# A change to a kernel

A Trainium2 kernel in raw Bass. Each change is traced through the code before it is run; then its result is given, and at the end why.

## The inputs

From the reference program:

~~~python
D_MODEL = 1024
BATCH = 1
SEQ = 512
DEPTH = 1
HEAD_DIM = 128
MIX_WIDTH = D_MODEL
GDN_WIDTH = MIX_WIDTH // 2
RET_WIDTH = MIX_WIDTH - GDN_WIDTH
GDN_HEADS = GDN_WIDTH // HEAD_DIM
RET_HEADS = RET_WIDTH // HEAD_DIM
SHORT_CONV = 4
FFN_CONV = 3
D_FF = ((8 * D_MODEL // 3 + 255) // 256) * 256
CHUNK = 64
RET_ROPE_BASE = 10000.0
EPS = 1e-6
IN_SPLITS = (GDN_WIDTH, GDN_WIDTH, GDN_WIDTH, GDN_WIDTH, GDN_HEADS, GDN_HEADS,
             RET_WIDTH, RET_WIDTH, RET_WIDTH, RET_WIDTH)
IN_COLS = 4 * GDN_WIDTH + 2 * GDN_HEADS + 4 * RET_WIDTH
DEPTH_2 = 2
N_MIXERS = 3
HEAD_DIM_2 = 64
BLOCK = 128
D_FF_2 = 4 * D_MODEL
A_HEADS = D_MODEL // HEAD_DIM_2
A_GROUPS = ((128, 1, 6), (512, 4, 5), (2048, 16, 5))
B_HEADS = D_MODEL // (2 * HEAD_DIM_2)
C_HEADS = D_MODEL // HEAD_DIM_2
C_KV_HEADS = 4
C_GROUP = C_HEADS // C_KV_HEADS
GRID_W = 64
ROPE_THETA = 10000.0
AXIS_ROPE_DIM = HEAD_DIM_2 // 2
NUM_BUCKETS = 32
REL_MAX_DISTANCE = 1024
REL_BIAS_HEADS = A_HEADS
def setup_inputs(seed=0):
    out = dict(first_inputs(seed))
    for name, value in second_inputs(seed + 1).items():
        if name != "x":
            out[name + "_2"] = value
    return out
def setup_inputs(seed=0):
    import zlib
    import numpy as np
    out = dict(_drawn_inputs(seed))
    spreads = {}
    factors = {'gdn_norm_w': 5.841,
     'mlp_norm_w': 3.957,
     'norm_mix_g_2': 4.802,
     'norm_final_g_2': 8.258,
     'b_lambda_2': 5.019,
     'b_subln_g_2': 45.772,
     'norm_mlp_g_2': 3.367}
    for name, (base, spread) in spreads.items():
        noise = np.random.default_rng([zlib.crc32(name.encode()), seed]).standard_normal(out[name].shape)
        drawn = base * np.exp(spread * noise) if base else spread * noise
        out[name] = __import__('jax').numpy.asarray(drawn.astype(out[name].dtype))
    for name, factor in factors.items():
        out[name] = (out[name] * factor).astype(out[name].dtype)
    return out
~~~

## The kernel

This version passes the check below. Parts that the changes do not touch are left out, as marked.

~~~python
import math
from contextlib import ExitStack
import numpy as np
import concourse.bass as bass
from concourse import mybir
F32 = mybir.dt.float32
F32R = mybir.dt.float32r
ALU = mybir.AluOpType
ACT = mybir.ActivationFunctionType
AX_X = mybir.AxisListType.X
P = 128
SEQ = 512
D = 1024
KD = D // P
TOK = SEQ // P
EPS = 1e-6
FAR = 1e30
GDN_HEADS = 4
RET_HEADS = 4
# ... lines 20 to 24 left out
HEADS = 16
HD = 64
BUCKETS = 32
DIFF_HEADS = 8
LAMBDA_INIT = 0.8 - 0.6 * math.exp(-0.3)
GROUPS = ((1, 6), (4, 5), (16, 5))
SIDE = 64
GC = 256
UNIT = KD * GC
def t5_bucket(rel):
    half = BUCKETS // 2
    exact = half // 2
    n = np.abs(rel)
    nf = np.maximum(n, 1).astype(np.float32)
# ... lines 39 to 56 stand in the diff
for _name, _n in CONST_PARTS:
    CONST_AT[_name] = (CONST_COLS, _n)
    CONST_COLS += _n
ALL_COLS = CONST_COLS
for _name, _n in LATE_PARTS:
    CONST_AT[_name] = (ALL_COLS, _n)
    ALL_COLS += _n
FIRST_CONSTS = 3 * P + 1
def shape_constants():
    c = np.zeros((P, ALL_COLS), np.float32)
    def put(name, a):
        at, n = CONST_AT[name]
        c[:, at:at + n] = np.asarray(a, np.float64).reshape(P, n)
    i, j = np.arange(P)[:, None], np.arange(P)[None, :]
    put("ident", i == j)
# ... lines 72 to 81 left out
    put("turn", turn)
    lev = np.zeros((P, LEVELS * P))
    row, pair = i % SIDE, np.arange(SIDE)[None, :]
    lev[:, 0:SIDE] = (row % 2 == 1) & (pair == row - 1)
    lev[:, SIDE:2 * SIDE] = row == pair
    for n in range(1, LEVELS - 1):
        q = np.arange(SIDE // 2)[None, :]
        lev[:, P + (n - 1) * SIDE // 2:P + n * SIDE // 2] = row >> n == 2 * (q >> n)
    put("levels", lev)
    angle = np.repeat(1.0 / (np.float32(10000.0) ** np.linspace(0.0, 1.0, P // 2, dtype=np.float32)), 2)
    phase = angle[:, None].astype(np.float32) * np.arange(SEQ, dtype=np.float32)[None, :]
    put("cos", np.cos(phase.astype(np.float64)))
    put("sin", np.sin(phase.astype(np.float64)))
    gap = np.arange(SEQ)[None, :] - np.arange(P)[:, None]
    dec = np.zeros((P, RET_HEADS, SEQ))
# ... lines 97 to 112 stand in the diff
    put("fold_mask", np.concatenate([i % 4 == k, i // 32 == k], 1))
    put("eps", np.full((P, 1), EPS))
    return c
NEAR_STARTS = ((0, 64), (-64, 64), (-64, 0))
# ... lines 117 to 122 left out
PAR_N = 0
# ... lines 124 to 128 left out
PART_OF = [next(i for i, (a, b) in enumerate(PARTS_IN) if a <= f < b) for f in range(KD)]
LAST_IN = len(PARTS_IN) - 1
def laid_out(inputs):
    x = inputs["x"][0].T.reshape(KD, P, SEQ)
    rows = [inputs[n].reshape(-1, P) for n in ("gdn_conv_w", "attn_norm_w", "mlp_norm_w", "final_norm_w", "norm_mix_g_2",
# ... lines 134 to 144 stand in the diff
    def __init__(self, weights, kt, upg, cols, step, iters):
        self.laid = len(weights.shape) == 4
# ... lines 147 to 149 left out
        self.u0, self.g0 = Projection.units, Projection.groups
        Projection.units += self.per * iters
        Projection.groups += len(cols) * iters
        self.norm = False
def build(nc, t, out):
# ... lines 155 to 158 left out
    def sb(name, shape, dt=F32):
        return ctx.enter_context(nc.sbuf_tensor(name, shape, dt))
# ... lines 161 to 163 left out
    with ctx:
        hT = sb("hT", [P, KD, SEQ])
        raw = sb("raw", [P, 2, UNIT])
        w_hi = sb("w_hi", [P, 2, UNIT], F32R)
        w_lo = sb("w_lo", [P, 2, UNIT], F32R)
        consts = sb("consts", [P, CONST_COLS])
        par = sb("par", [P, PAR_N])
        ffn_w = sb("ffn_w", [P, FFN_CONV_ROWS])
        scratch = sb("scratch", [P, KD, SEQ])
# ... lines 173 to 179 stand in the diff
            at, n = CONST_AT[name]
            v = consts[:, at:at + n]
            return v
        ident, upper, ones = const("ident"), const("upper"), const("ones")
        mean_head, mean_model = const("mean_head"), const("mean_model")
        eps = const("eps")
        def par_col(name, n=0):
            return par[:, PAR_AT[name] + n:PAR_AT[name] + n + 1]
        def tiles_of(v):
            return [v[:, k, :] for k in range(v.shape[1])]
        _, x_rows = region(("x_behind", [P, KD, SEQ], F32), ("x_rows", [P, TOK, D], F32))
# ... lines 191 to 194 left out
            ("g_A", [P, TOK, 4, P], F32), ("g_kd", [P, TOK, 4, P], F32), ("g_X", [P, TOK, 4, P], F32), ("g_rp", [P, TOK, SEQ], F32),
            ("proj", [P, 32, SEQ], F32), ("g_u", [P, 4, P], F32), ("g_S", [P, 4, P], F32), ("g_small", [P, 14, 16], F32))
# ... lines 197 to 204 stand in the diff
            ("a_pT", [P, 4, SEQ], F32))
        spent = CONST_AT["turn"][0]
        a_vn = consts[:, spent:spent + 15 * P].rearrange("p (c d) -> p c d", c=5)
        a_vc = consts[:, spent + 15 * P:spent + 27 * P].rearrange("p (c d) -> p c d", c=4)
# ... lines 209 to 219 stand in the diff
        MIX_ORDER = tuple(range(8))
        ATT_HI, ATT_LO = tiles_of(ff_hi)[8:16], tiles_of(ff_lo)[0:8]
        N_HI, N_LO, FF_HI, FF_LO = (tiles_of(v) for v in (n_hi, n_lo, ff_hi, ff_lo))
        a_cls = scratch[:, 0:2, :].rearrange("p a s -> p (a s)")[:, 0:5 * P].rearrange("p (h k) -> p h k", h=5)
        a_far = scratch[:, 1:3, :].rearrange("p a s -> p (a s)")[:, P:6 * P].rearrange("p (h k) -> p h k", h=5)
# ... lines 225 to 230 left out
        b_s = scratch[:, :, :].rearrange("p (a j) s -> p a j s", j=2)
        g_eR = scratch[:, 0:4, :].rearrange("p c (h d) -> p c h d", h=4)
        g_T, g_Y = (scratch[:, 2 * i:2 * i + 2, :].rearrange("p a (c h d) -> p (a c) h d", c=2, h=4) for i in range(2))
        HALVES = (slice(0, SIDE), slice(SIDE, P))
# ... lines 235 to 239 left out
        r_model, r_head = r_cols[:, 0:TOK], r_cols[:, TOK:TOK + 8 * TOK]
# ... lines 241 to 256 left out
        norm_sq, norm_six, norm_two, norm_r, norm_hi, norm_lo = (
            sem(n) for n in ("norm_sq", "norm_six", "norm_two", "norm_r", "norm_hi", "norm_lo"))
# ... lines 259 to 263 left out
        def at(name):
            if name not in stages:
                stages[name] = sem(name)
            return stages[name]
        w_in, w_out = t["w_units"], t["w_out"][0]
        w_up, w_down = t["w_up"][0], t["w_down"][0]
# ... lines 270 to 279 left out
        UNIT_KINDS = (((0, 0), (1, 0), (2, 0), (0, 1), (1, 1), (2, 1), (0, 2), (1, 2), (0, 3), (1, 3), (2, 2), (2, 3)),
                      ((0, 0), (1, 0), (2, 0), (0, 1), (1, 1), (2, 1), (0, 2), (1, 2), (0, 3), (1, 3), (2, 2), (2, 3)))
        p_qkvs, p_o, p_in, p_dn = [], [], [], []
# ... lines 283 to 292 left out
        for ph in residual_from.values():
            ph.norm = True
        p_qkv = p_qkvs[1]
# ... lines 296 to 301 left out
        A_KEYS = [((1, 4, 7, 9)[tile // 2], tile % 2 == 1) for tile, _ in A_PAIRS]
# ... lines 303 to 305 left out
        A_TURNED = {56: 0, 63: 1, 66: 2, 82: 3, 90: 4, 97: 5, 110: 6, 142: 7, 147: 8, 187: 9}
        A_VALUES = {58: 0, 67: 1, 82: 2, 88: 3, 106: 4, 122: 5, 123: 6, 185: 7, 187: 8}
        A_STAGED = {51: (0, 0), 52: (0, 1), 57: (0, 2), 97: (1, 0), 99: (1, 1), 103: (1, 2), 178: (2, 0), 179: (2, 1),
                    181: (2, 2), 186: (3, 0)}
        A_HIGH = {19: 1, 26: 2, 43: 3, 63: 4, 83: 5, 90: 6, 113: 7, 132: 8, 148: 9, 167: 10, 170: 11}
        A_LOW = {32: 2, 58: 3, 69: 4, 86: 5, 100: 6, 118: 7, 130: 8, 144: 9, 175: 10, 179: 11}
        A_IN_PLACE = {29: 0, 44: 1}
        A_GROUPS = {176: 0}
        A_SPREAD = {179: 0}
# ... lines 315 to 365 left out
        AFTER_KS = {1: [("rv", c) for c in range(TOK)], 2: [("ro", 0)], 3: [("ro", 1)]}
# ... lines 367 to 373 stand in the diff
            ring += [(name, c) for c in range(TOK)]
        ring += [("rot", n) for n in range(4)]
        ring += [("A0", c) for c in range(TOK)]
        for n in range(1, LEVELS):
            ring += [("P", n, c) for c in range(TOK)] + LEVEL_BESIDE.get(n, []) + [("Z", n, c) for c in range(TOK)]
            if n < LEVELS - 1:
                ring += [("T", n, c) for c in range(TOK)]
        for c in range(TOK):
            ring += ([("ks", c)] if c else []) + AFTER_KS.get(c, []) + [("u", c)] + [("rs", c, j) for j in range(TOK)]
            ring += ([("ds", c)] if c < TOK - 1 else []) + [("o", c)]
        ring += [("ro", 2), ("ro", 3), ("rms", 0)] + [("rms_b", n) for n in range(4)] + [("rms", 1)]
        ring += [("rms_b", n) for n in range(4, 8)]
        ring += norm_ring(1)
        ring += [("norm", 2), ("norm_b", 2), ("norm_b", 3)]
# ... lines 388 to 425 left out
        def ring_slot(key):
            i, before = ring_place[key]
            return bank[i], ring_free[i], before
        def ring_group(pe, key):
            b, free, before = ring_slot(key)
            if before:
                pe.wait_ge(free, before)
            return b
        def ring_filled(ins):
            ins.then_inc(ring_ready, 1)
        def ring_read(eng, key):
            b, free, before = ring_slot(key)
            eng.wait_ge(ring_ready, ring_at[key] + 1)
            return b
        def ring_done(eng, ins, key):
            b, free, before = ring_slot(key)
            ins.then_inc(free, 1)
            eng.wait_ge(free, before + 1)
# ... lines 444 to 457 left out
        def own_dve(dve, ins):
            own(dve, ins, d_own)
# ... lines 460 to 467 left out
        PARTS = ((0, 4), (4, 6), (6, 8))
        NORM = {n: i for i, n in enumerate((0, 1, 2, 4, 5, 6, 7))}
        ADDED = {n: i for i, n in enumerate((0, 1, 4, 5, 6, 7))}
# ... lines 471 to 473 left out
        def done(eng, ins, what, value):
            ins.then_inc(what, 1)
            eng.wait_ge(what, value)
# ... lines 477 to 479 left out
        ab = g_small[:, 12:14, :].rearrange("p a (c e) -> p (a c) e", e=8)
# ... lines 481 to 484 left out
        def over(v, n):
            return v.unsqueeze(1).broadcast_to([v.shape[0], n, v.shape[1]])
# ... lines 487 to 495 left out
        def weight_loads(sp, ph):
            def round_(it, first):
                for j in range(1 if first else 0, ph.per):
                    g, q = divmod(j, ph.upg)
                    if not first or j >= 2:
                        sp.wait_ge(lo_ready, it * ph.per + ph.u0 + j - 1)
# ... lines 502 to 528 left out
        def _(sp):
# ... lines 530 to 539 left out
        def level_rows(n):
            at0 = P + (n - 1) * SIDE // 2
            return const("levels")[:, at0:at0 + SIDE // 2]
        def mixer_pool(pool):
# ... lines 544 to 555 left out
            pool.wait_ge(w_used, p_ret[3].u0 + 2)
# ... lines 557 to 566 left out
            pool.wait_ge(ring_ready, ring_at[("ro", RET_HEADS - 1)] + 1)
            pool.dma_start(hT[:, 0:4, :], t["x_tiles"][:, 0:4, :]).then_inc(at("x_loaded_again"), 16)
        table = t["bias_table"]
        def shifts(row, at0, n):
            return bass.AP(tensor=table.tensor, offset=row * RB_COLS + at0, ap=[[1, P], [1, n]])
        def norm_pool(pool, n):
            two, i = scratch[:, 0:2, :], ADDED[n]
            pool.wait_ge(norm_sq, 3 * NORM[n] + 1)
            done(pool, pool.tensor_tensor(two, two, scratch[:, 2:4, :], ALU.add), at("norm_four"), i + 1)
            pool.wait_ge(norm_sq, 3 * NORM[n] + 2)
            done(pool, pool.tensor_tensor(two, two, scratch[:, 4:6, :], ALU.add), at("norm_pairs"), i + 1)
            pool.tensor_tensor(scratch[:, 0, :], scratch[:, 0, :], scratch[:, 1, :], ALU.add).then_inc(norm_six, 1)
        def shifts_of(row, rows, at0, n):
# ... lines 580 to 602 stand in the diff
            for h in range(DIFF_HEADS):
                if h >= 2:
                    ring_taken(pool, ("bs", 4 * (h - 2) + 3, 1))
                for j in range(2):
                    pool.dma_start(b_bias[:, h % 2, j, :], shifts(2 * h + j, RB1, 896)).then_inc(at("b_bias%d" % (h % 2)), 16)
        @block.gpsimd
        def _(pool):
            pool.wait_ge(w_loaded[1], 16)
# ... lines 611 to 620 stand in the diff
            norm_pool(pool, 1)
            pool.wait_ge(at("bias_stored"), 16)
# ... lines 623 to 633 left out
        def project(pe, ph, hi, lo, tiles_ready=None, norm=None, pairs_ready=None, order=range(KD), between=None, begun=0):
            def three(j, g, tile, k, src, start, final):
                return products(proj_bank[2 * g + tile], j, tile, k, hi[src], lo[src], start, final)
            def round_(it, by_tile):
                for g in range(2):
                    pe.wait_ge(bank_free, it * 2 + ph.g0 + g + 1)
                    for q in range(ph.upg):
                        j = g * ph.upg + q
                        first = by_tile and ph.u0 + j == 0
# ... lines 643 to 647 left out
                        else:
                            pe.wait_ge(lo_ready, it * ph.per + ph.u0 + j + 1)
# ... lines 650 to 683 left out
                        if by_tile and j == 0 and norm:
                            norm_sums(pe, norm)
# ... lines 686 to 693 left out
            elif ph.iters > begin:
                with pe.Fori(begin, ph.iters) as it:
                    round_(it, False)
        def norm_sums(pe, n):
# ... lines 698 to 725 stand in the diff
            b = ring_group(pe, key)
            for k, n in enumerate(tiles):
                ins = one_head_sums(pe, b, k, squares(n), ready, n, weight)
            ring_filled(ins)
# ... lines 730 to 734 left out
        def four_transposes(pe, key, src):
            b = ring_group(pe, key)
            for i in range(4):
                ins = nc.tensor.transpose(b[:, i * P:(i + 1) * P], src(i), ident)
            ring_filled(ins)
# ... lines 740 to 904 left out
        def output(pe, ph, unit, k, hi, lo, ready):
            if k == 0:
                pe.wait_ge(bank_free, ph.g0 + unit + 1)
                pe.wait_ge(lo_ready, ph.u0 + unit + 1)
# ... lines 909 to 918 left out
        def keys(v, group, part):
# ... lines 920 to 932 left out
        def layer_a_tensor(pe):
            ph = p_qkvs[0]
            for step in range(A_STEPS):
                u, tile, k = step // (2 * KD), step // KD % 2, step % KD
                attention_a_parts(pe, step)
                if step % (2 * KD) == 0:
                    pe.wait_ge(lo_ready, ph.u0 + u + 1)
# ... lines 940 to 945 left out
                elif k == 0:
                    if u <= 2:
                        pe.wait_ge(bank_free, ph.g0 + u + 1)
                    elif tile == 0:
                        pe.wait_ge(at("a_tile0"), u)
                    else:
                        pe.wait_ge(bank_free, ph.g0 + u + 2)
# ... lines 953 to 961 stand in the diff
            for unit, k in A_OUT:
                if (unit, k) == (0, 1):
                    values_staged(pe, 3, 1)
                elif (unit, k) == (1, 0):
# ... lines 966 to 970 left out
                elif (unit, k) == (0, 2):
                    shares_spread(pe, 2)
                elif (unit, k) == (0, 3):
                    weighted_values(pe, 10)
            project(pe, p_o[0], ATT_HI, ATT_LO, begun=1)
        def attention_a_parts(pe, step):
            if step in A_SCORES:
# ... lines 978 to 980 left out
                if second:
                    pe.wait_ge(bank_free, p_qkvs[0].g0 + u + 3)
# ... lines 983 to 1013 left out
        def values_staged(pe, r, part):
            if part == 0:
                pe.wait_ge(*((at("a_tile0"), 12) if r == 3 else (bank_free, p_qkvs[0].g0 + (2, 5, 10)[r] + 3)))
# ... lines 1017 to 1020 left out
        def weighted_values(pe, n):
# ... lines 1022 to 1028 left out
            for k, (i, c) in enumerate(a_parts(n)):
                for e, (group, hh) in enumerate(a_heads(n)):
                    v, first = ((a_vn, 0), (a_vc, 6), (a_vb, 10))[group]
                    cols = (2 * tile + e - first) * HD
                    near = group == 0
# ... lines 1034 to 1040 left out
        def layer_b_tensor(pe):
            ph = p_qkv
            for step in range(B_STEPS):
                u, tile, k = step // (2 * KD), step // KD % 2, step % KD
                attention_b_parts(pe, step)
                if step % (2 * KD) == 0:
                    pe.wait_ge(lo_ready, ph.u0 + u + 1)
# ... lines 1048 to 1099 left out
        def output_b(pe, unit, k):
            ph = p_o[1]
            if k == 0:
                pe.wait_ge(lo_ready, ph.u0 + unit + 1)
# ... lines 1104 to 1148 left out
        def head_values(pe, head, chunks):
# ... lines 1150 to 1156 left out
            if chunks[-1] == TOK - 1:
                ring_filled(ins)
        @block.tensor
        def _(pe):
            project(pe, p_conv, N_HI, N_LO, (norm_lo, 0), 0)
            pe.wait_ge(at("ab_lo"), 1)
            b = ring_group(pe, ("ab",))
            for k in range(KD):
                nc.tensor.matmul(b[0:16, :], ab_both[:, k, :], n_hi[:, k, :], start=k == 0, stop=False)
                ins = nc.tensor.matmul(b[0:8, :], ab_hi[:, k, :], n_lo[:, k, :], start=False, stop=k == KD - 1)
            ring_filled(ins)
# ... lines 1168 to 1174 stand in the diff
                for c in range(TOK):
# ... lines 1176 to 1181 stand in the diff
            decay_rows(pe)
            project(pe, p_ret[0], N_HI, N_LO, between=lambda: unit_lengths(pe, 0))
# ... lines 1184 to 1203 left out
            pe.wait_ge(norm_two, ADDED[7] + 1)
# ... lines 1205 to 1207 left out
            pe.wait_ge(norm_sq, 3 * NORM[7] + 4)
# ... lines 1209 to 1214 left out
        def split_hi(act, v0, s, it=0, per=0):
            act.wait_ge(w_loaded[s], it * (8 * per) + 16 * (v0 // 2 + 1))
            if v0 >= 2:
                act.wait_ge(w_used, it * per + v0 - 1)
            act.activation(w_hi[:, s, :], raw[:, s, :], ACT.Copy).then_inc(hi_ready, 1)
            act.wait_ge(hi_ready, it * per + v0 + 1)
        def split_lo(dve, v0, s, it=0, per=0):
            dve.wait_ge(hi_ready, it * per + v0 + 1)
            dve.tensor_tensor(w_lo[:, s, :], raw[:, s, :], w_hi[:, s, :].bitcast(F32), ALU.subtract).then_inc(lo_ready, 1)
            dve.wait_ge(lo_ready, it * per + v0 + 1)
# ... lines 1225 to 1251 left out
        def rounds(eng, ph, mine, own_per, split, group, early=None, between=None, leave=False):
# ... lines 1253 to 1273 left out
        def group_tile(eng, ph, it, g, tile):
            if tile == 0:
                eng.wait_ge(tile0_ready, it * 2 + ph.g0 + g + 1)
            else:
                eng.wait_ge(w_used, it * ph.per + ph.u0 + (g + 1) * ph.upg)
# ... lines 1279 to 1287 left out
        def input_weight(n, f):
            if n == 2:
                return both_w[:, f:f + 1]
            name, w0 = {0: ("attn_norm", 0), 1: ("mlp_norm", 0), 4: ("mlp_g", 0), 5: ("mix_g", KD), 6: ("mlp_g", KD)}[n]
# ... lines 1292 to 1295 left out
        def norm_scalar(act, n):
            ph = residual_from.get(n)
            if ph:
                own_splits(act, ph, split_hi)
            if n == 0:
                first_inputs_scalar(act)
            for part, (a, b) in enumerate(PARTS) if n else ():
                if part == 1:
                    next_split(act, n, split_hi, 0)
# ... lines 1305 to 1312 left out
            own_act(act, act.activation(act_mark[:, :], eps, ACT.Sqrt))
            if n:
                next_split(act, n, split_hi, 1)
            if n == 2:
                ring_taken(act, ("norm", 2))
                done(act, act.activation(r_cols[:, 0:2 * TOK], r_cols[:, 0:2 * TOK], ACT.Sqrt), at("two_roots"), 1)
                return
            b = ring_read(act, ("norm", n))
            ring_done(act, act.activation(r_model, b[:, 0:TOK], ACT.Sqrt, bias=eps), ("norm", n))
        def first_inputs_scalar(act):
# ... lines 1323 to 1325 left out
            for i, (f, end) in enumerate(PARTS_IN):
                high(f)
                first_split_hi(act, i)
                if end > f + 1:
# ... lines 1330 to 1362 left out
        def last_norm_vector(dve):
# ... lines 1364 to 1372 left out
            for f in (6, 7):
# ... lines 1374 to 1380 left out
                if f == 6:
                    dve.wait_ge(norm_six, ADDED[7] + 1)
                    dve.wait_ge(norm_sq, 3 * NORM[7] + 3)
                    done(dve, dve.tensor_tensor(scratch[:, 0, :], scratch[:, 0, :], scratch[:, 6, :], ALU.add), norm_two, ADDED[7] + 1)
            b = ring_read(dve, ("norm", 7))
            ring_done(dve, dve.tensor_reduce(r_model, b[:, 0:2 * TOK].rearrange("p (x c) -> p c x", x=2), AX_X, ALU.add), ("norm", 7))
# ... lines 1387 to 1393 left out
        def norm_vector(dve, n):
# ... lines 1395 to 1397 left out
            if ph:
                own_splits(dve, ph, split_lo)
            if n:
                low(*PARTS[0])
                residual_group(dve, ph, ph.iters - 1, 0)
                low(*PARTS[1])
                next_split(dve, n, split_lo, 0)
                residual_group(dve, ph, ph.iters - 1, 1)
                low(*PARTS[2])
            else:
                first_inputs_vector(dve)
                two = scratch[:, 0:2, :]
                dve.wait_ge(norm_sq, 1)
                done(dve, dve.tensor_tensor(two, two, scratch[:, 2:4, :], ALU.add), at("norm_four"), 1)
                dve.wait_ge(norm_sq, 2)
# ... lines 1413 to 1434 stand in the diff
            b = ring_read(dve, ("norm_b", 3))
# ... lines 1436 to 1445 left out
        rn2 = scratch[:, 6:8, :]
# ... lines 1447 to 1715 left out
        def _(act):
            act.dma_start(par[:, :], t["params"]).then_inc(params_loaded, 16)
# ... lines 1718 to 1750 left out
            act.wait_ge(at("weights_multiplied"), 1)
# ... lines 1752 to 1760 left out
            act.wait_ge(norm_r, NORM[7] + 1)
# ... lines 1762 to 1797 left out
            ring_done(dve, dve.tensor_copy(ab_rows, b[0:16, :]), ("ab",))
        def gate_inputs(dve):
            b = ring_read(dve, ("ab_turned",))
            ring_done(dve, dve.tensor_reduce(ab, b[:, 0:64].rearrange("p (c w e) -> p c e w", w=2, e=8), AX_X, ALU.add), ("ab_turned",))
# ... lines 1802 to 1815 left out
            ring_done(dve, dve.tensor_copy(g_small[:, 5:7, :].rearrange("p a c -> p (a c)"), b[:, 0:32]), ("gc",))
# ... lines 1817 to 1853 left out
        def turned_vector(dve, tiles, add=True):
# ... lines 1855 to 1957 left out
        def copies(dve, ph, tile0, between=None, leave=False, after=None):
# ... lines 1959 to 1996 left out
        def layer_a_vector(dve):
            ph = p_qkvs[0]
            def taken_tile(u, tile):
                kind, r = UNIT_KINDS[0][u]
                if tile == 0:
                    dve.wait_ge(tile0_ready, ph.g0 + u + 1)
                else:
                    dve.wait_ge(w_used, ph.u0 + u + 1)
# ... lines 2005 to 2012 left out
                src, roots = (bass.AP(tensor=v.tensor, offset=v.offset + (SEQ - 1 if kind else 0), ap=[v.ap[0]] + turn)
                              for v in (src, roots))
                if kind:
# ... lines 2016 to 2025 left out
            def scores(n):
# ... lines 2027 to 2034 stand in the diff
                    b = ring_read(dve, ("s", n, e))
                    for k, i in enumerate(tiles):
                        if group == 0:
                            bias = a_near[:, hh, 0 if i == 0 else 2 if i == TOK - 1 else 1, :]
                        else:
                            bias = (a_cls, a_far)[group - 1][:, hh, :]
                        ins = dve.tensor_tensor_reduce(a_s[:, 2 * (n % 2) + e, k * w:(k + 1) * w], b[:, k * w:(k + 1) * w], bias, 1.0,
                                                       -FAR, ALU.add, ALU.max, accum_out=stat_m[:, group, i, hh:hh + 1])
# ... lines 2043 to 2069 left out
                own_dve(dve, dve.tensor_tensor(groups, groups, const("one_of_heads").unsqueeze(2).broadcast_to([P, 3, 4]), ALU.mult))
# ... lines 2071 to 2091 left out
            def scaled(n):
                ring_taken(dve, ("pv", n))
                for g, rows, last in (((0, slice(0, P), n == 2),) if n < 3 else ((1, slice(0, P), False),) if n < 5 else
# ... lines 2095 to 2098 left out
                    if last:
                        own_dve(dve, ins)
# ... lines 2101 to 2109 left out
            for step in range(A_STEPS):
                u, off = divmod(step, 2 * KD)
                if u == 1 and off == 0:
                    own_dve(dve, dve.memset(a_stat[:, 0:72], -FAR))
                    own_dve(dve, dve.memset(a_stat[:, 72:144], 1.0))
                    taken_tile(0, 0)
                    split_lo(dve, ph.u0 + 2, 0)
                    taken_tile(0, 1)
                elif u and off % KD == 0:
                    taken_tile((step - 1) // (2 * KD), 1 - off // KD)
                if step in A_SCORED:
# ... lines 2121 to 2144 left out
        def layer_b_vector(dve):
            ph = p_qkv
            sums, neg_lam, sub = b_small[:, 40:42], b_small[:, 42:43], b_small[:, 43:44]
            def taken_tile(u, tile):
                kind, r = UNIT_KINDS[1][u]
                if tile == 0:
                    dve.wait_ge(tile0_ready, ph.g0 + u + 1)
                else:
                    dve.wait_ge(w_used, ph.u0 + u + 1)
# ... lines 2154 to 2251 left out
        def _(dve):
            done(dve, dve.memset(b_mark[:, :], 0.0), marks_ready, 1)
            dve.memset(g_S[:, :, :], 0.0).then_inc(bank_free, 2)
            dve.memset(g_u[:, :, :], 0.0).then_inc(ff_lo_ready, 1)
            dve.wait_ge(bank_free, 2)
# ... lines 2257 to 2265 stand in the diff
            def scaled(it, g):
                for tile in range(2):
# ... lines 2268 to 2273 left out
            def conv(it, g):
                for tile in range(2):
                    n = 2 * g + tile
                    dve.wait_ge(at("conv_y"), it * 4 + n + 1)
                    for back in (1, 2, 3):
                        w = par[:, bass.ds(it * 4 + PAR_AT["gdn_conv"] + (3 - back) * 12 + n, 1)]
                        y = proj[:, bass.ds(it * 4 + n, 1), back:SEQ]
                        ins = dve.scalar_tensor_tensor(y, taken[:, n, 0:SEQ - back].unsqueeze(1), w, y, ALU.mult, ALU.add)
                        if back < 3 or tile == 0:
                            own_dve(dve, ins)
                done(dve, ins, at("conv_done"), it * 2 + g + 1)
# ... lines 2285 to 2297 stand in the diff
            copies(dve, p_ret[0], 16, lambda: length_reciprocals(dve, 0))
            length_reciprocals(dve, 1)
# ... lines 2300 to 2323 left out
            for c in range(TOK):
                b = ring_read(dve, ("y", TOK + c))
                ring_done(dve, dve.tensor_scalar(x_rows[:, c, SEQ:2 * SEQ], b[:, :], r_model[:, c:c + 1], None, ALU.mult), ("y", TOK + c))
def kernel(**inputs):
# ... lines 2328 to 2332 left out
    arrays = {f"in_{n}": _np.ascontiguousarray(inputs[n]) for n in INPUTS}
    arrays.update({f"in_{n}": _np.ascontiguousarray(a) for n, a in laid_out(inputs).items()})
# ... lines 2335 to 2337 left out
    for name, a in arrays.items():
        tensors[name[3:]] = nc.dram_tensor(name, a.shape, _mybir.dt.from_np(a.dtype), kind="ExternalInput").ap()
    tensors["bias_table"] = nc.dram_tensor("bias_table", (HEADS, RB_COLS), _mybir.dt.float32, kind="Internal").ap()
# ... lines 2341 to 2345 stand in the diff
~~~

## The check

Each version is built for the chip and then run in the instruction-level simulator with its race detector on. The run must end, and the outputs must be finite and agree with the reference within bounds. A version can fail by a data race, a semaphore race, a deadlock, NaN or inf, wrong values, a read of memory that it has not written, or a refusal by the build. The simulator fills memory that was never written with NaN and refuses most reads of bytes that still belong to an earlier tile.

## Change 1, to the kernel above

~~~diff
--- before.py
+++ after.py
@@ -39,18 +39,31 @@
     large = exact + (np.log(nf / np.float32(exact)) / np.float32(math.log(1024 / exact))
                      * np.float32(half - exact)).astype(np.int32)
     return np.where(rel > 0, half, 0) + np.where(n < exact, n, np.minimum(large, half - 1))
-RB1, RB4, RB_COLS = 0, 1024, 1536
+RB1, RB4, RBN, RB_COLS = 0, 1024, 1280, 1664
+RB_PARTS = ((0, 512), (512, 1024), (1024, 1536), (1536, 1664))
+MASKS = 3
 def bias_one_hot():
     rel = np.zeros(RB_COLS, np.int64)
     rel[RB1:RB1 + 1023] = 511 - np.arange(1023)
     rel[RB4:RB4 + 255] = 4 * (127 - np.arange(255))
-    return (t5_bucket(rel)[None, :] == np.arange(BUCKETS)[:, None]).astype(np.float32)
+    rel[RBN:RBN + 383] = 191 - np.arange(383)
+    masks = np.zeros((MASKS, RB_COLS))
+    masks[0, RBN:RBN + 383] = np.where(np.abs(191 - np.arange(383)) <= SIDE, 0.0, -FAR)
+    apart = 127 - np.arange(255)
+    masks[1, RB4:RB4 + 255] = np.where(np.abs(apart) <= SIDE, 0.0, -FAR)
+    masks[2, RB4:RB4 + 255] = np.where(apart % 4 == 0, 0.0, -FAR)
+    hot = t5_bucket(rel)[None, :] == np.arange(BUCKETS)[:, None]
+    return np.concatenate([hot, masks], 0).astype(np.float32)
+def bias_weights(rel_bias):
+    first = np.cumsum([0] + [n for _, n in GROUPS])
+    heads = np.arange(HEADS)[None, :]
+    takes = (heads >= first[:3, None]) & (heads < first[1:, None])
+    return np.concatenate([rel_bias.reshape(BUCKETS, HEADS), takes.astype(rel_bias.dtype)], 0)
 MIXER_RING = ("kt", "vt", "A0", "P", "Z", "T", "ks", "u", "o", "ds", "rv", "rs", "ro")
 LEVELS = 7
 CONST_PARTS = [("ident", P), ("mean_model", P), ("ones", P), ("eps", 1), ("upper", P), ("mean_head", P), ("far_upper", P),
                ("far_lower", P), ("turn", P), ("levels", LEVELS * P), ("cos", SEQ), ("sin", SEQ),
-               ("ret_decay", RET_HEADS * SEQ), ("mask_near", 3 * 2 * P), ("mask_class", P), ("mask_far", P),
-               ("one_of_heads", 3)]
+               ("ret_decay", RET_HEADS * SEQ), ("one_of_heads", 3)]
 LATE_PARTS = [("fold", P), ("fold_mask", 2 * TOK)]
 CONST_AT = {}
 CONST_COLS = 0
@@ -97,16 +110,6 @@
     for h in range(RET_HEADS):
         dec[:, h] = np.where(gap >= 0, (1.0 - 2.0 ** (-5.0 - h)) ** np.maximum(gap, 0), 0.0) * P ** -0.5
     put("ret_decay", dec)
-    near = np.zeros((P, 3, 2, P))
-    for kind, deltas in enumerate(NEAR_STARTS):
-        for half, delta in enumerate(deltas):
-            rel = delta + 127 - j - i
-            near[:, kind, half] = np.where(np.abs(rel) <= SIDE, 0.0, -FAR)
-    near[:, 0, 1, 64:] = -FAR
-    near[:, 2, 1, 64:] = -FAR
-    put("mask_near", near)
-    put("mask_class", np.where(np.abs(127 - j - i) <= SIDE, 0.0, -FAR))
-    put("mask_far", np.where((127 - j - i) % 4 == 0, 0.0, -FAR))
     put("one_of_heads", np.ones((P, 1)) * np.array([1.0 / n for _, n in GROUPS]))
     put("fold", i % 32 == j // 4)
     k = np.arange(TOK)[None, :]
@@ -134,11 +137,12 @@
                                                "norm_mlp_g_2", "norm_final_g_2", "gdn_norm_w", "b_subln_g_2")]
     rows += [np.repeat(inputs[n].reshape(-1, 1), P, 1) for n in ("gdn_a_log", "gdn_dt_bias")]
     taps = inputs["mlp_conv_w"].reshape(FFN_CONV_ROWS, P)
-    w_in = inputs["w_in"][0]
+    w_in, rel_bias = inputs["w_in"][0], bias_weights(inputs["rel_bias_2"])
     w_units = np.concatenate([w_in[:, :2048], w_in[:, 2056:]], 1).reshape(KD, P, -1, GC)
     w_ab = w_in[:, 2048:2056].reshape(KD, P, 8)
     return {"x_tiles": x.transpose(1, 0, 2), "params": np.concatenate(rows, 0).T, "ffn_taps": taps.T,
-            "w_units": w_units.transpose(1, 2, 0, 3), "w_ab": w_ab.transpose(1, 0, 2)}
+            "w_units": w_units.transpose(1, 2, 0, 3), "w_ab": w_ab.transpose(1, 0, 2),
+            "bias_weights": rel_bias}
 class Projection:
     units = 0
     groups = 0
@@ -173,7 +177,7 @@
         rstd = sb("rstd", [P, SEQ])
         r_cols = sb("r_cols", [P, TOK + 8 * TOK])
         both_w = sb("both_w", [P, KD])
-        two_sums = sb("two_sums", [P, KD, 2])
+        two_sums = sb("two_sums", [P, KD])
         b_mark = sb("b_mark", [P, 2])
         act_mark = sb("act_mark", [P, 1])
         def const(name, shape=None):
@@ -197,8 +201,8 @@
         g_m, g_dT = (hT[:, 4 * i:4 * i + 4, :].rearrange("p c (h d) -> p c h d", h=4) for i in range(2))
         _, ab_raw, ab_both, one_hot, rel_bias, bias_rows = region(
             ("early_behind", [P, (2 * KD + 24) * SEQ], F32), ("ab_raw", [P, KD, 8], F32), ("ab_both", [P, KD, 16], F32R),
-            ("one_hot", [BUCKETS, RB_COLS], F32),
-            ("rel_bias", [BUCKETS, HEADS], F32), ("bias_rows", [HEADS, RB_COLS], F32))
+            ("one_hot", [BUCKETS + MASKS, RB_COLS], F32),
+            ("rel_bias", [BUCKETS + MASKS, HEADS], F32), ("bias_rows", [HEADS, RB_COLS], F32))
         _, a_q, a_k, a_near, a_vb, a_stage, a_pT = region(
             ("a_behind", [P, 2 * KD * SEQ], F32), ("a_q", [P, KD, SEQ], F32), ("a_k", [P, KD, SEQ], F32),
             ("a_near", [P, 6, 3, 2 * P], F32), ("a_vb", [P, 4, 3 * P], F32), ("a_stage", [P, 2, SEQ], F32),
@@ -209,11 +213,12 @@
         a_fold = consts[:, spent + 27 * P:spent + 28 * P]
         a_stat = consts[:, spent + 28 * P:spent + 28 * P + 344]
         a_s = scratch[:, 4:8, :]
+        weighted_sq = a_stage[:, 0, :]
         _, b_q, b_k, b_v, b_bias, b_stage, b_lam, b_small = region(
             ("n_behind", [P, 2 * KD * SEQ], F32), ("b_q", [P, KD, SEQ], F32), ("b_k", [P, KD, SEQ], F32),
             ("b_v", [P, DIFF_HEADS, TOK, P], F32), ("b_bias", [P, 2, 2, 896], F32), ("b_stage", [P, 2, SEQ], F32),
             ("b_lam", [P, 4, HD], F32), ("b_small", [P, 48], F32))
-        late = CONST_AT["levels"][0]
+        late = spent
         b_at = consts[:, late:late + 8 * SEQ].rearrange("p (h k s) -> p h k s", h=2, k=TOK)
         MIX_HI = [ff_hi[:, 4 + n, :] for n in range(4)] + [ff_lo[:, 8 + n, :] for n in range(4)]
         MIX_LO = [ff_hi[:, 8 + n, :] for n in range(4)] + [ff_lo[:, 4 + n, :] for n in range(4)]
@@ -367,7 +372,7 @@
         def norm_ring(n):
             return [("norm", n), ("norm_b", n)]
         ring = []
-        ring += norm_ring(0) + [("ab",), ("bias", 0), ("bias", 1), ("ab_turned",), ("bias", 2), ("gc",)]
+        ring += norm_ring(0) + [("ab",), ("bias", 0), ("bias", 1), ("ab_turned",), ("bias", 2), ("bias", 3), ("gc",)]
         ring += [("R", c) for c in range(TOK)]
         ring += [("l2", 0), ("l2", 1)] + [("l2_b", n) for n in range(8)]
         for name in ("gram", "qk"):
@@ -580,23 +585,19 @@
             return bass.AP(tensor=table.tensor, offset=row * RB_COLS + at0, ap=[[1, P], [RB_COLS, rows], [1, n]])
         def attention_a_pool(pool):
             group_left(pool, p_down[1], 3)
+            for n, kind in enumerate((0, 2)):
+                done(pool, pool.memset(a_near[:, :, kind, P + SIDE:2 * P], -FAR), at("a_edges"), n + 1)
             for kind in range(3):
                 for half in range(2):
-                    d = NEAR_STARTS[kind][half]
-                    pool.dma_start(a_near[:, :, kind, half * P:half * P + P], shifts_of(0, 6, RB1 + 384 - d, P)).then_inc(at("a_bias"), 16)
-            pool.wait_ge(at("a_bias"), 16 * 6)
-            near = a_near[:, :, :, :].rearrange("p h k c -> p h (k c)")
-            for n, v in enumerate((near[:, 0:2], near[:, 2:6])):
-                done(pool, pool.tensor_tensor(v, v, over(const("mask_near"), v.shape[1]), ALU.add), at("a_masked"), n + 1)
+                    at0 = RBN + SIDE - NEAR_STARTS[kind][half]
+                    keys = P if kind == 1 or half == 0 else SIDE
+                    pool.dma_start(a_near[:, :, kind, half * P:half * P + keys], shifts_of(0, 6, at0, keys)).then_inc(at("a_bias"), 16)
             ring_taken(pool, ("norm", 2))
             pool.dma_start(a_cls, shifts_of(6, 5, RB4, P)).then_inc(at("a_bias"), 16)
             pool.dma_start(a_far, shifts_of(11, 5, RB4, P)).then_inc(at("a_bias"), 16)
             for name, dst in (("fold", a_fold), ("fold_mask", fold_mask)):
                 c0, n = CONST_AT[name]
                 pool.dma_start(dst, t["consts"][:, c0:c0 + n]).then_inc(at("fold_loaded"), 16)
-            pool.wait_ge(at("a_bias"), 16 * (6 + 2))
-            for n, (v, m) in enumerate(((a_cls, "mask_class"), (a_far, "mask_far"))):
-                done(pool, pool.tensor_tensor(v, v, over(const(m), 5), ALU.add), at("a_masked"), n + 3)
         def attention_b_pool(pool):
             group_left(pool, p_dn[1], 3)
             pool.dma_start(b_lam[:, :, :], t["b_lambda_2"][0].partition_broadcast(P)).then_inc(at("lam_loaded"), 16)
@@ -611,10 +612,10 @@
             pool.dma_start(ab_raw[:, :, :], t["w_ab"]).then_inc(ab_loaded, 16)
             pool.wait_ge(w_loaded[0], 32)
             pool.dma_start(one_hot[:, :], t["one_hot"]).then_inc(at("bias_in"), 16)
-            pool.dma_start(rel_bias[:, :], t["rel_bias_2"]).then_inc(at("bias_in"), 16)
+            pool.dma_start(rel_bias[:, :], t["bias_weights"]).then_inc(at("bias_in"), 16)
             pool.dma_start(consts[:, FIRST_CONSTS:CONST_COLS], t["consts"][:, FIRST_CONSTS:CONST_COLS]).then_inc(rest_loaded, 16)
             pool.dma_start(ffn_w[:, :], t["ffn_taps"]).then_inc(at("ffn_taps_loaded"), 16)
-            for n in range(RB_COLS // SEQ):
+            for n in range(len(RB_PARTS)):
                 ring_taken(pool, ("bias", n))
             pool.dma_start(t["bias_table"], bias_rows[:, :]).then_inc(at("bias_stored"), 16)
             mixer_pool(pool)
@@ -698,28 +699,23 @@
             b = ring_group(pe, ("norm", n))
             if n == 0:
                 pe.wait_ge(consts_loaded, 16)
-            pe.wait_ge(norm_six, ADDED[n] + 1)
             pe.wait_ge(norm_two, ADDED[n] + 1)
             for c in range(TOK):
-                for f in (0, 6):
-                    ins = nc.tensor.matmul(b[:, c:c + 1], scratch[:, f, c * P:(c + 1) * P], mean_model[:, 0:1],
-                                           start=f == 0, stop=f == 6)
+                ins = nc.tensor.matmul(b[:, c:c + 1], scratch[:, 0, c * P:(c + 1) * P], mean_model[:, 0:1], start=True, stop=True)
             ring_filled(ins)
         def norm_spread(pe, n):
             pe.wait_ge(norm_r, NORM[n] + 1)
             spread(pe, ("norm_b", n), r_model, 0)
             if n == 2:
                 spread(pe, ("norm_b", 3), r_head, 0)
-        def two_sums_of(pe, c):
-            b = ring_slot(("norm", 2))[0]
-            if c == 0:
-                ring_group(pe, ("norm", 2))
-                pe.wait_ge(norm_sq, 3 * NORM[2] + 3)
-            for f in range(KD):
-                ins = nc.tensor.matmul(b[:, 2 * c:2 * c + 2], scratch[:, f, c * P:(c + 1) * P], two_sums[:, f, :],
-                                       start=f == 0, stop=f == KD - 1)
-            if c == TOK - 1:
-                ring_filled(ins)
+        def two_sums_of(pe):
+            b = ring_group(pe, ("norm", 2))
+            pe.wait_ge(at("two_summed"), 1)
+            for c in range(TOK):
+                nc.tensor.matmul(b[:, c:c + 1], scratch[:, 0, c * P:(c + 1) * P], mean_model[:, 0:1], start=True, stop=True)
+                ins = nc.tensor.matmul(b[:, TOK + c:TOK + c + 1], weighted_sq[:, c * P:(c + 1) * P], mean_model[:, 0:1],
+                                       start=True, stop=True)
+            ring_filled(ins)
         def spread(pe, key, r, n):
             four_transposes(pe, key, lambda c: r[:, 4 * n + c:4 * n + c + 1].broadcast_to([P, P]))
         def head_sums(pe, key, squares, ready, tiles, weight):
@@ -953,9 +949,9 @@
                 ins = products(proj_bank[2 * (u == 1) + tile], u, tile, k, N_HI[k], N_LO[k], k == 0, k == KD - 1)
                 if k == KD - 1:
                     ins.then_inc(w_used if tile else tile0_ready, 1)
-                if u == 1 and tile == 0 and k % 2 == 1:
-                    two_sums_of(pe, k // 2)
-                elif u == 1 and (tile, k) == (1, 1):
+                if u == 1 and (tile, k) == (0, 5):
+                    two_sums_of(pe)
+                elif u == 1 and (tile, k) == (0, 7):
                     norm_spread(pe, 2)
             shares_turned(pe, 10)
             pe.wait_ge(bank_free, ph.g0 + 11 + 3)
@@ -1168,7 +1164,8 @@
             pe.wait_ge(at("bias_in"), 32)
             def bias_products(n):
                 b = ring_group(pe, ("bias", n))
-                ring_filled(nc.tensor.matmul(b[0:HEADS, :], rel_bias[:, :], one_hot[:, n * SEQ:(n + 1) * SEQ], start=True, stop=True))
+                c0, c1 = RB_PARTS[n]
+                ring_filled(nc.tensor.matmul(b[0:HEADS, 0:c1 - c0], rel_bias[:, :], one_hot[:, c0:c1], start=True, stop=True))
             def gates_turned():
                 b = ring_group(pe, ("ab_turned",))
                 ring_taken(pe, ("ab",))
@@ -1176,6 +1173,7 @@
                     ins = nc.tensor.transpose(b[:, 16 * c:16 * c + 16], ab_rows[:, c * P:(c + 1) * P], ident[0:16, 0:16])
                 ring_filled(ins)
                 bias_products(2)
+                bias_products(3)
             bias_products(0)
             bias_products(1)
             project(pe, p_gate, N_HI, N_LO, between=gates_turned)
@@ -1413,22 +1411,37 @@
                 done(dve, dve.tensor_tensor(two, two, scratch[:, 4:6, :], ALU.add), at("norm_pairs"), 1)
                 done(dve, dve.tensor_tensor(scratch[:, 0, :], scratch[:, 0, :], scratch[:, 1, :], ALU.add), norm_six, 1)
             if n == 2:
+                two_sums_vector(dve)
                 next_split(dve, n, split_lo, 1)
                 two_norms_vector(dve)
                 return
             dve.wait_ge(norm_sq, 3 * NORM[n] + 3)
-            done(dve, dve.tensor_tensor(scratch[:, 6, :], scratch[:, 6, :], scratch[:, 7, :], ALU.add), norm_two, ADDED[n] + 1)
+            own_dve(dve, dve.tensor_tensor(scratch[:, 6, :], scratch[:, 6, :], scratch[:, 7, :], ALU.add))
+            dve.wait_ge(norm_six, ADDED[n] + 1)
+            done(dve, dve.tensor_tensor(scratch[:, 0, :], scratch[:, 0, :], scratch[:, 6, :], ALU.add), norm_two, ADDED[n] + 1)
             if n:
                 next_split(dve, n, split_lo, 1)
             ring_taken(dve, ("norm", n))
             done(dve, dve.reciprocal(r_model, r_model), norm_r, NORM[n] + 1)
             b = ring_read(dve, ("norm_b", n))
             ring_done(dve, dve.tensor_copy(rstd[:, :], b[:, :]), ("norm_b", n))
+        def two_sums_vector(dve):
+            dve.wait_ge(norm_sq, 3 * NORM[2] + 3)
+            dve.wait_ge(at("weights_multiplied"), 1)
+            for f in range(KD):
+                if f == 0:
+                    ins = dve.tensor_scalar(weighted_sq, scratch[:, f, :], two_sums[:, f:f + 1], None, ALU.mult)
+                else:
+                    ins = dve.scalar_tensor_tensor(weighted_sq, scratch[:, f, :], two_sums[:, f:f + 1], weighted_sq, ALU.mult, ALU.add)
+                own_dve(dve, ins)
+            two = scratch[:, 0:2, :]
+            for f in (2, 4, 6):
+                own_dve(dve, dve.tensor_tensor(two, two, scratch[:, f:f + 2, :], ALU.add))
+            done(dve, dve.tensor_tensor(scratch[:, 0, :], scratch[:, 0, :], scratch[:, 1, :], ALU.add), at("two_summed"), 1)
         def two_norms_vector(dve):
             b = ring_read(dve, ("norm", 2))
-            mean = b[:, 0:2 * TOK].rearrange("p (c n) -> p n c", n=2)
-            own_dve(dve, dve.tensor_scalar(r_model, mean[:, 0, :], EPS, None, ALU.add))
-            ring_done(dve, dve.scalar_tensor_tensor(r_head[:, 0:TOK], r_model, EPS, mean[:, 1, :], ALU.mult, ALU.add), ("norm", 2))
+            own_dve(dve, dve.tensor_scalar(r_model, b[:, 0:TOK], EPS, None, ALU.add))
+            ring_done(dve, dve.scalar_tensor_tensor(r_head[:, 0:TOK], r_model, EPS, b[:, TOK:2 * TOK], ALU.mult, ALU.add), ("norm", 2))
             dve.wait_ge(at("two_roots"), 1)
             r = r_cols[:, 0:2 * TOK]
             done(dve, dve.reciprocal(r, r), norm_r, NORM[2] + 1)
@@ -2027,8 +2040,11 @@
                 tile, tiles = A_PAIRS[n]
                 nt = len(tiles)
                 w = SEQ // nt
-                if n in (0, 2, 6, 8):
-                    dve.wait_ge(at("a_masked"), {0: 1, 2: 2, 6: 3, 8: 4}[n])
+                if n == 0:
+                    dve.wait_ge(at("a_edges"), 2)
+                    dve.wait_ge(at("a_bias"), 16 * 6)
+                elif n == 6:
+                    dve.wait_ge(at("a_bias"), 16 * (6 + 2))
                 if n >= 2:
                     dve.wait_ge(ring_ready, ring_at[("pt", n - 2, 1)] + 1)
                 for e, (group, hh) in enumerate(a_heads(n)):
@@ -2257,9 +2273,7 @@
             dve.wait_ge(params_loaded, 16)
             norm_vector(dve, 0)
             w0, w1 = PAR_AT["final_norm"], PAR_AT["mix_g"]
-            own_dve(dve, dve.memset(two_sums[:, :, 0], 1.0 / D))
-            own_dve(dve, dve.scalar_tensor_tensor(two_sums[:, :, 1], par[:, w0:w0 + KD], 1.0 / D, par[:, w0:w0 + KD],
-                                                  ALU.mult, ALU.mult))
+            own_dve(dve, dve.tensor_tensor(two_sums[:, :], par[:, w0:w0 + KD], par[:, w0:w0 + KD], ALU.mult))
             done(dve, dve.tensor_tensor(both_w[:, :], par[:, w0:w0 + KD], par[:, w1:w1 + KD], ALU.mult), at("weights_multiplied"), 1)
             dve.wait_ge(at("ab_hi"), 1)
             done(dve, dve.tensor_tensor(ab_lo, ab_raw[:, :, :], ab_hi.bitcast(F32), ALU.subtract), at("ab_lo"), 1)
@@ -2285,13 +2299,14 @@
             rounds(dve, p_conv, d_own, 10, split_lo, conv, scaled)
             gate_rows(dve)
             def bias_taken(n):
-                b = ring_read(dve, ("bias", n))
-                ring_done(dve, dve.tensor_copy(bias_rows[:, n * SEQ:(n + 1) * SEQ], b[0:HEADS, :]), ("bias", n))
+                b, (c0, c1) = ring_read(dve, ("bias", n)), RB_PARTS[n]
+                ring_done(dve, dve.tensor_copy(bias_rows[:, c0:c1], b[0:HEADS, 0:c1 - c0]), ("bias", n))
             bias_taken(0)
             bias_taken(1)
             def gates():
                 gate_inputs(dve)
                 bias_taken(2)
+                bias_taken(3)
                 gates_vector(dve)
             copies(dve, p_gate, 12, gates, after=lambda: decay_sums(dve))
             decays_vector(dve)
@@ -2341,5 +2356,5 @@
     out = nc.dram_tensor("out_0", (1, SEQ, D), _mybir.dt.float32, kind="ExternalOutput").ap()
     build(nc, tensors, out)
     return _run(nc, [arrays], core_ids=[0]).results[0]["out_0"]
-INPUTS = ["w_out", "w_up", "w_down", "rel_bias_2",
+INPUTS = ["w_out", "w_up", "w_down",
           "a_w_qkv_2", "a_w_o_2", "b_w_qkv_2", "b_lambda_2", "b_w_o_2", "mlp_w_in_2", "mlp_w_out_2"]
~~~

### Trace

**Step 1. The hunks in order.**
- Table constants: `RBN = 1280`, `RB_COLS` from 1536 to 1664, `RB_PARTS`, three mask rows in the one-hot, `bias_weights`. The three mask constants leave `CONST_PARTS`.
- `shape_constants`: the mask `put` calls go. `laid_out` adds `bias_weights`.
- `two_sums` becomes `[P, KD]`. `one_hot` and `rel_bias` get 35 rows. `weighted_sq = a_stage[:, 0, :]`. `late = spent`.
- Ring: `("bias", 3)` is added before `("gc",)`.
- `attention_a_pool`: memsets counted by `a_edges`, six DMAs into `a_near`, no Pool waits on `a_bias`, no mask adds.
- Pool start: `t["bias_weights"]` is loaded, with four bias ring waits.
- PE: `norm_sums` reads slot 0 only, `two_sums_of` runs once and waits `two_summed`, `bias_products` uses `RB_PARTS`.
- DVE: `norm_two` now follows the 0+6 add. `two_sums_vector` is new, `two_norms_vector` has a new column layout, `scores` waits `a_edges` and `a_bias`, and `two_sums` and `bias_taken` change.
- `INPUTS` drops `rel_bias_2`.

**Step 2. Do the table indices reproduce the old bias and mask?** `at0 = RBN + SIDE - d`; at partition p and key j the offset into the near part is 64 - d + p + j, so rel = 191 - that = 127 + d - p - j, the old formula. For d = -64 the largest offset is 128 + 127 + 127 = 382, inside 383. For d = 64 it starts at 0. Kinds 0 and 2 load only 64 keys in half 1, and the memset fills `P + SIDE:2 * P` with -FAR, where the old mask had -FAR. `RB4` parts hold masks 1 and 2, and `takes` gives row 0 to heads 0-5, row 1 to 6-10, row 2 to 11-15. Columns of `RB1` have zero masks, so layer B sees plain bias. 0 times -1e30 is finite. The values agree.

**Step 3. Bias matmuls and ring.** Widths are 512, 512, 512, 128, each within a 2 KiB bank. The contraction is 35 rows on both operands. PE issues ab_turned, bias 2, bias 3 inside `gates_turned`; DVE takes them in that order in `gates`, before gc. The last row copy covers 1536:1664, so `bias_rows` is fully written before the Pool store, which waits for all four. The ring's bank count is left out; DVE consumes bias 0 and 1 before it enters `gates`, so no cycle appears.

**Step 4. Do the early buffers grow into something live?** Early end was 20480+64+128+1536+16+1536 = 23760 words, now 20480+64+128+1664+16+1664 = 24016. In 512-word tiles both ends lie in tile 46. The layer A region reaches 8192+8192+4608+1536+1024+2048 = 25600, so if the regions share one arena the space is there. The region code is left out.

**Step 5. Constants.** From `turn` the columns are 128+896+512+512+2048 = 4096, then `one_of_heads`. The `a_*` views end at 28·128+344 = 3928 < 4096, so `one_of_heads` survives. `b_at` at the new `late` spans exactly 4096 columns and ends where `one_of_heads` begins, inside `consts`. The added first 128 columns were `a_vn` space, dead by layer B.

**Step 6. The ordinary norm.** For n = 0 DVE itself brings `norm_six` to 1 and then waits 1. For the others Pool increments it after `norm_sq` values 1 and 2, both below the value 3 that DVE has already waited for. DVE adds 6+7, then 0+6, and increments `norm_two`; PE waits `norm_two` and reads slot 0. Nothing printed makes Pool need the split that DVE does afterwards. In norm 7 the 0+6 add was already there.

**Step 7. The double norm.** `two_sums` is w squared, and `mean_model` supplies 1/D. DVE reads all eight squares into `weighted_sq` before it changes them, each op closed by `own_dve`. The fold 2, 4, 6 into `two`, then 0+1, gives the full sum. PE at u=1, k=5 waits `two_summed`; columns 0:4 and 4:8 match the reads. Each matmul has start and stop on its own column, so cleared bits harm nothing.

Is `a_stage` live then? DVE has passed `residual_group` for the last group, which waits for the last `w_used`, so p_down no longer reads that memory. The first value tile is u = 2, taken after a `tile0_ready` that PE raises after these matmuls in order. Both uses close there. `norm_spread` at k=7 waits `norm_r`, which needs `two_roots` and the bank filled at k=5; no cycle.

**Step 8. Do the `a_near` waits still identify their DMAs?** Pool issues six DMAs, each `.then_inc(at("a_bias"), 16)`, total 96. Before the change, `pool.wait_ge(at("a_bias"), 16 * 6)` stood next, so nothing else incremented the semaphore until all six had landed. That wait is gone. Pool now goes to `ring_taken(pool, ("norm", 2))`, which DVE's `ring_done` satisfies; DVE has not waited on `a_bias` by then. Pool then issues `a_cls` and `a_far`, each +16 on the same `a_bias`, so up to 128 can arrive.

DVE at n = 0 does `dve.wait_ge(at("a_bias"), 16 * 6)`. Its order against the issue of the seventh DMA is free: both follow the norm 2 ring release, and DVE reaches n = 0 only later in layer A.

**Step 9. Can the seventh and eighth increments stand in for part of the first six?** The Trainium skill's DMA page states that each completion is up to 16 separate engine increments, that a count can be filled by a later DMA's early engines while an earlier DMA has not landed, and that one queue does not order completion. With DMA 6 at 10 of 16, DMAs 1-5 give 80, DMA 6 gives 10, and 6 from DMA 7 reach 96. DVE then reads `a_near` with part of kind 2's second half missing. No other wait closes this: `a_edges` counts memsets only, issued before the DMAs. So the wait for 96 can be met by different increments.

**Step 10. Remaining waits.** At n = 6 DVE waits 128, the total of all eight, so that is exact. n = 2 and n = 8 need no further wait for the bytes. The memset and the DMAs write disjoint columns. `fold_loaded` is its own semaphore.

**Step 11. Weighing.** Table, norms, ring and spaces hold on the printed lines. The one fault is the removed Pool wait between the six near DMAs and the two that share `a_bias`: a threshold of 96 with 128 increments possibly in flight. It would show as a semaphore race at the first layer A scores; the unordered read of `a_near` is its consequence. In timing the near DMAs may well land early, so values might be right, but the race detector is on. The forecast is a semaphore race.

Verdict before the run: it fails with a semaphore race (chance of passing: 14 in 100).

### Result

The version failed with a semaphore race.

~~~text
SemaphoreRace: DVE (I-11954) waits for semaphore $160 a_bias >= 96, which can be met by Pool (I-752) (incremented it to 16), Pool (I-753) (incremented it to 32), Pool (I-754) (incremented it to 48), Pool (I-755) (incremented it to 64), Pool (I-756) (incremented it to 80), Pool (I-757) (incremented it to 96) and also by Pool (I-754) (incremented it to 48), Pool (I-755) (incremented it to 64), Pool (I-756) (incremented it to 80), Pool (I-757) (incremented it to 96), Pool (I-759) (incremented it to 112), Pool (I-760) (incremented it to 128): on hardware the wait may pass after either.
~~~

## Trying a fix

Step 9 found this fault. In the message DVE I-11954 waits for `a_bias` >= 96; the increments of Pool I-752 to I-757 are the six near DMAs, and I-759 and I-760 are `a_cls` and `a_far`. A repair can keep the last two out of that count.

~~~diff
--- before.py
+++ after.py
@@ -594,6 +594,6 @@
                     pool.dma_start(a_near[:, :, kind, half * P:half * P + keys], shifts_of(0, 6, at0, keys)).then_inc(at("a_bias"), 16)
             ring_taken(pool, ("norm", 2))
-            pool.dma_start(a_cls, shifts_of(6, 5, RB4, P)).then_inc(at("a_bias"), 16)
-            pool.dma_start(a_far, shifts_of(11, 5, RB4, P)).then_inc(at("a_bias"), 16)
+            pool.dma_start(a_cls, shifts_of(6, 5, RB4, P)).then_inc(at("a_bias_rest"), 16)
+            pool.dma_start(a_far, shifts_of(11, 5, RB4, P)).then_inc(at("a_bias_rest"), 16)
             for name, dst in (("fold", a_fold), ("fold_mask", fold_mask)):
                 c0, n = CONST_AT[name]
@@ -2045,5 +2045,5 @@
                     dve.wait_ge(at("a_bias"), 16 * 6)
                 elif n == 6:
-                    dve.wait_ge(at("a_bias"), 16 * (6 + 2))
+                    dve.wait_ge(at("a_bias_rest"), 16 * 2)
                 if n >= 2:
                     dve.wait_ge(ring_ready, ring_at[("pt", n - 2, 1)] + 1)
~~~

`a_bias` now totals exactly 96 and `a_bias_rest` exactly 32, so each wait needs every increment of its semaphore. DVE still waits for both groups before reading them, at n = 0 and n = 6. The risks are one more semaphore, a wait on `a_bias` in a line left out, and a second fault in the norm, the ring or the reused `a_stage` that the first one hid. The printed orderings there hold, so a pass is likely. Chance of passing: 85 in 100.

The patched version passed the check.

The run confirms that with `a_bias_rest` the detector finds no race and the values agree; the patched version was not run on a chip. The patch cures the fault. It adds no wait, so Pool may still issue the last two DMAs while near ones are in flight, and it gives up only one more semaphore name. That no left-out line waits on `a_bias` was a guess, and the pass fits it. No other printed place needs the same mend.

## Why change 1 failed

The deciding rule is that a wait must not be reachable by different sets of completions. It comes from the message; the Trainium skill's page "DMA: Bandwidth & Descriptors" gives the reason, since two DMAs in flight that share a semaphore can fill each other's count. Before the change, Pool's own wait for all six protected these lines. By that page a chip could be harmed as well: DVE could add stale bytes of `a_near` as bias.

The trace in hindsight. The forecast was right. Step 8 decided it by following the deleted Pool wait to the two later DMAs. Step 9 gave a partial case, 80 + 10 + 6 = 96, where the message gives whole DMAs, 4·16 + 2·16 = 96. Both are valid mixes of the same race.

Step 4 rested on the left-out region code. Step 7 rested on the left-out bodies of `residual_group` and of the value staging. Step 8 rested on the left-out `ring_taken` and `A_SCORED`; the result shows that no order there satisfied the checker. The patched version keeps every other hunk of the change and passed, so the check found nothing wrong in what steps 4 and 7 left open. No run tested those hunks alone.

To carry over. When a change deletes a wait standing between two batches of DMAs that count on one semaphore, check every remaining wait below the new total: later completions may fill it unless the later batch is ordered after that wait or after the earlier batch's completions. Where neither order holds, give each batch its own semaphore or restore a wait.
